# Rescheduling the FFN hidden-block turn: DMA store and load split apart, copies into hid_t moved later, y_s given a new home

A Trainium2 kernel in raw Bass, reviewed for correctness before it was run.

## The reference

~~~python
import jax, jax.numpy as jnp
from jax import lax
import numpy as np
D_MODEL = 2048
BATCH = 1
SEQ = 256
DEPTH = 1
MLA_HEADS = 16
MLA_QK_DIM = 128
MLA_V_DIM = 128
MLA_Q_RANK = 512
MLA_KV_RANK = 256
IDX_HEADS = 16
IDX_DIM = 64
IDX_TOPK_MAX = 256
Q_BLOCK = 128
GLA_HEADS = 4
GLA_KEY_DIM = D_MODEL // 2
GLA_VAL_DIM = D_MODEL
GLA_GATE_RANK = 16
GLA_GATE_TAU = 16.0
GLA_CHUNK = 64
FFN_HIDDEN = -(-8 * D_MODEL // (3 * 256)) * 256
N_MIXERS = 2
DEEPNORM_ALPHA = (2 * DEPTH) ** 0.25
DEEPNORM_BETA = (8 * DEPTH) ** -0.25
NORM_EPS = 1e-5
kernel_name = "hybrid_dsa_gla_deepnorm"
def _rms_norm(x, g):
    xf = x.astype(jnp.float32)
    y = xf * lax.rsqrt(jnp.mean(xf * xf, axis=-1, keepdims=True) + NORM_EPS)
    return (y * g.astype(jnp.float32)).astype(x.dtype)
def _layer_norm(x, g, b):
    xf = x.astype(jnp.float32)
    mu = jnp.mean(xf, axis=-1, keepdims=True)
    var = jnp.mean(jnp.square(xf - mu), axis=-1, keepdims=True)
    y = (xf - mu) * lax.rsqrt(var + NORM_EPS)
    return (y * g.astype(jnp.float32) + b.astype(jnp.float32)).astype(x.dtype)
def _swiglu(x, w_gate, w_up, w_down):
    return (jax.nn.silu(x @ w_gate) * (x @ w_up)) @ w_down
def _dsa_mixer(x, w_in, q_norm, kv_norm, w_uq, w_qidx, w_uk, w_uv, w_out):
    B, S, _ = x.shape
    topk = min(IDX_TOPK_MAX, S // 4)
    n_blocks = S // Q_BLOCK
    proj = x @ w_in
    c_q, c_kv, k_idx, w_idx = jnp.split(
        proj, [MLA_Q_RANK, MLA_Q_RANK + MLA_KV_RANK, MLA_Q_RANK + MLA_KV_RANK + IDX_DIM], axis=-1)
    c_q = _rms_norm(c_q, q_norm)
    c_kv = _rms_norm(c_kv, kv_norm)
    key_pos = jnp.arange(S)
    w_scale = IDX_HEADS ** -0.5
    d_scale = IDX_DIM ** -0.5
    attn_scale = MLA_QK_DIM ** -0.5
    def block(i):
        start = i * Q_BLOCK
        q_pos = start + jnp.arange(Q_BLOCK)
        cq = lax.dynamic_slice_in_dim(c_q, start, Q_BLOCK, axis=1)
        wq = lax.dynamic_slice_in_dim(w_idx, start, Q_BLOCK, axis=1)
        q_i = (cq @ w_qidx).reshape(B, Q_BLOCK, IDX_HEADS, IDX_DIM)
        logits = jnp.einsum('bqhd,bsd->bqhs', q_i, k_idx).astype(jnp.float32) * d_scale
        score = jnp.einsum('bqh,bqhs->bqs', wq.astype(jnp.float32) * w_scale, jax.nn.relu(logits))
        causal = key_pos[None, :] <= q_pos[:, None]
        score = jnp.where(causal[None], score, -jnp.inf)
        _, sel = lax.top_k(score, topk)
        valid = sel <= q_pos[None, :, None]
        kv_sel = jax.vmap(lambda c, ix: c[ix])(c_kv, sel)
        q = (cq @ w_uq).reshape(B, Q_BLOCK, MLA_HEADS, MLA_QK_DIM)
        q_lat = jnp.einsum('bqhd,hdr->bqhr', q, w_uk)
        s = jnp.einsum('bqhr,bqkr->bqhk', q_lat, kv_sel).astype(jnp.float32) * attn_scale
        s = jnp.where(valid[:, :, None, :], s, -jnp.inf)
        p = jax.nn.softmax(s, axis=-1).astype(x.dtype)
        o_lat = jnp.einsum('bqhk,bqkr->bqhr', p, kv_sel)
        return jnp.einsum('bqhr,hrv->bqhv', o_lat, w_uv)
    o = lax.map(block, jnp.arange(n_blocks))
    o = o.transpose(1, 0, 2, 3, 4).reshape(B, S, MLA_HEADS * MLA_V_DIM)
    return o @ w_out
def _gla_mixer(x, w_in, w_gk_up, b_gk, head_norm, w_out):
    B, S, _ = x.shape
    H = GLA_HEADS
    dk = GLA_KEY_DIM // H
    dv = GLA_VAL_DIM // H
    C = GLA_CHUNK
    n = S // C
    proj = x @ w_in
    q, k, v, r, g_lr = jnp.split(
        proj, [GLA_KEY_DIM, 2 * GLA_KEY_DIM, 2 * GLA_KEY_DIM + GLA_VAL_DIM,
               2 * GLA_KEY_DIM + 2 * GLA_VAL_DIM], axis=-1)
    log_a = jax.nn.log_sigmoid((g_lr @ w_gk_up + b_gk).astype(jnp.float32)) / GLA_GATE_TAU
    def to_chunks(t, d):
        return t.astype(jnp.float32).reshape(B, n, C, H, d).transpose(1, 0, 3, 2, 4)
    qc = to_chunks(q, dk) * (dk ** -0.5)
    kc = to_chunks(k, dk)
    vc = to_chunks(v, dv)
    gc = to_chunks(log_a, dk)
    tri = jnp.tril(jnp.ones((C, C), dtype=bool))
    def step(state, inp):
        qi, ki, vi, gi = inp
        b = jnp.cumsum(gi, axis=2)
        b_last = b[:, :, -1:, :]
        q_e = qi * jnp.exp(b)
        k_e = ki * jnp.exp(-b)
        intra = jnp.where(tri, jnp.einsum('bhik,bhjk->bhij', q_e, k_e), 0.0)
        o = jnp.einsum('bhik,bhkv->bhiv', q_e, state) + jnp.einsum('bhij,bhjv->bhiv', intra, vi)
        k_dec = ki * jnp.exp(b_last - b)
        state = jnp.exp(b_last[:, :, 0, :])[..., None] * state + jnp.einsum('bhjk,bhjv->bhkv', k_dec, vi)
        return state, o
    state0 = jnp.zeros((B, H, dk, dv), jnp.float32)
    _, o = lax.scan(step, state0, (qc, kc, vc, gc))
    o = o.transpose(1, 0, 3, 2, 4).reshape(B, S, H, dv)
    o = _rms_norm(o, head_norm).reshape(B, S, GLA_VAL_DIM).astype(x.dtype)
    return (o * jax.nn.silu(r)) @ w_out
def setup_inputs(seed: int = 0) -> dict:
    key = jax.random.key(seed)
    ks = iter(jax.random.split(key, 64))
    def nrm(shape, scale):
        return jax.random.normal(next(ks), shape, jnp.float32) * scale
    def gain(n):
        return 1.0 + nrm((n,), 0.02)
    D, F = D_MODEL, FFN_HIDDEN
    beta = DEEPNORM_BETA
    inp = {"x": nrm((BATCH, SEQ, D), 1.0)}
    inp["l0_w_in"] = nrm((D, MLA_Q_RANK + MLA_KV_RANK + IDX_DIM + IDX_HEADS), D ** -0.5)
    inp["l0_q_norm"] = gain(MLA_Q_RANK)
    inp["l0_kv_norm"] = gain(MLA_KV_RANK)
    inp["l0_w_uq"] = nrm((MLA_Q_RANK, MLA_HEADS * MLA_QK_DIM), MLA_Q_RANK ** -0.5)
    inp["l0_w_qidx"] = nrm((MLA_Q_RANK, IDX_HEADS * IDX_DIM), MLA_Q_RANK ** -0.5)
    inp["l0_w_uk"] = nrm((MLA_HEADS, MLA_QK_DIM, MLA_KV_RANK), MLA_KV_RANK ** -0.5)
    inp["l0_w_uv"] = nrm((MLA_HEADS, MLA_KV_RANK, MLA_V_DIM), MLA_KV_RANK ** -0.5)
    inp["l0_w_out"] = nrm((MLA_HEADS * MLA_V_DIM, D), beta * (MLA_HEADS * MLA_V_DIM) ** -0.5)
    inp["l0_ln1_g"] = gain(D)
    inp["l0_ln1_b"] = nrm((D,), 0.02)
    inp["l0_ffn_gate"] = nrm((D, F), D ** -0.5)
    inp["l0_ffn_up"] = nrm((D, F), D ** -0.5)
    inp["l0_ffn_down"] = nrm((F, D), beta * F ** -0.5)
    inp["l0_ln2_g"] = gain(D)
    inp["l0_ln2_b"] = nrm((D,), 0.02)
    inp["l1_w_in"] = nrm((D, 2 * GLA_KEY_DIM + 2 * GLA_VAL_DIM + GLA_GATE_RANK), D ** -0.5)
    inp["l1_w_gk_up"] = nrm((GLA_GATE_RANK, GLA_KEY_DIM), GLA_GATE_RANK ** -0.5)
    inp["l1_b_gk"] = nrm((GLA_KEY_DIM,), 0.1)
    inp["l1_head_norm"] = gain(GLA_VAL_DIM // GLA_HEADS)
    inp["l1_w_out"] = nrm((GLA_VAL_DIM, D), beta * GLA_VAL_DIM ** -0.5)
    inp["l1_ln1_g"] = gain(D)
    inp["l1_ln1_b"] = nrm((D,), 0.02)
    inp["l1_ffn_gate"] = nrm((D, F), D ** -0.5)
    inp["l1_ffn_up"] = nrm((D, F), D ** -0.5)
    inp["l1_ffn_down"] = nrm((F, D), beta * F ** -0.5)
    inp["l1_ln2_g"] = gain(D)
    inp["l1_ln2_b"] = nrm((D,), 0.02)
    return inp
def reference(x,
              l0_w_in, l0_q_norm, l0_kv_norm, l0_w_uq, l0_w_qidx, l0_w_uk, l0_w_uv, l0_w_out,
              l0_ln1_g, l0_ln1_b, l0_ffn_gate, l0_ffn_up, l0_ffn_down, l0_ln2_g, l0_ln2_b,
              l1_w_in, l1_w_gk_up, l1_b_gk, l1_head_norm, l1_w_out,
              l1_ln1_g, l1_ln1_b, l1_ffn_gate, l1_ffn_up, l1_ffn_down, l1_ln2_g, l1_ln2_b):
    layers = (
        ((l0_w_in, l0_q_norm, l0_kv_norm, l0_w_uq, l0_w_qidx, l0_w_uk, l0_w_uv, l0_w_out),
         (l0_ln1_g, l0_ln1_b, l0_ffn_gate, l0_ffn_up, l0_ffn_down, l0_ln2_g, l0_ln2_b)),
        ((l1_w_in, l1_w_gk_up, l1_b_gk, l1_head_norm, l1_w_out),
         (l1_ln1_g, l1_ln1_b, l1_ffn_gate, l1_ffn_up, l1_ffn_down, l1_ln2_g, l1_ln2_b)),
    )
    for i in range(DEPTH):
        mix_p, (ln1_g, ln1_b, w_gate, w_up, w_down, ln2_g, ln2_b) = layers[i]
        if i % N_MIXERS == 0:
            m = _dsa_mixer(x, *mix_p)
        else:
            m = _gla_mixer(x, *mix_p)
        x = _layer_norm(DEEPNORM_ALPHA * x + m, ln1_g, ln1_b)
        x = _layer_norm(DEEPNORM_ALPHA * x + _swiglu(x, w_gate, w_up, w_down), ln2_g, ln2_b)
    return x
_drawn_inputs = setup_inputs
def setup_inputs(seed=0):
    import zlib
    import numpy as np
    out = dict(_drawn_inputs(seed))
    spreads = {}
    factors = {'l0_q_norm': 5.219,
     'l0_kv_norm': 8.0,
     'l0_ln1_g': 2.674,
     'l0_ln1_b': 2.734,
     'l0_ln2_g': 2.791,
     'l0_ln2_b': 2.75}
    for name, (base, spread) in spreads.items():
        noise = np.random.default_rng([zlib.crc32(name.encode()), seed]).standard_normal(out[name].shape)
        drawn = base * np.exp(spread * noise) if base else spread * noise
        out[name] = __import__('jax').numpy.asarray(drawn.astype(out[name].dtype))
    for name, factor in factors.items():
        out[name] = (out[name] * factor).astype(out[name].dtype)
    return out
~~~

## The kernel before

This version passed the check below.

Parts that the change does not touch are left out, as marked.

~~~python
from contextlib import ExitStack
import numpy as np
import concourse.bass as bass
from concourse import mybir
F32 = mybir.dt.float32
F32R = mybir.dt.float32r
ACT = mybir.ActivationFunctionType
ALU = mybir.AluOpType
AX = mybir.AxisListType
P = 128
D = 2048
S = 256
TOK = S // P
KD = D // P
Q_RANK = 512
KV_RANK = 256
IDX_DIM = 64
IDX_HEADS = 16
HEADS = 16
HD = 128
TOPK = min(256, S // 4)
FFN = 5632
KF = FFN // P
ALPHA = 2.0 ** 0.25
EPS = 1e-5
ATTN_SCALE = HD ** -0.5
IDX_SCALE = (IDX_HEADS ** -0.5) * (IDX_DIM ** -0.5)
W_IN = Q_RANK + KV_RANK + IDX_DIM + IDX_HEADS
KQ = Q_RANK // P
KV = KV_RANK // P
GH = 4
GROUPS = HEADS // GH
KEYS = S + P
MASKED = 1e30
NOT_CAUSAL = -3.0e38
TAKEN = -3.4e38
NOT_TAKEN = -3.2e38
RAW_ELEMS = 2048
HALF = RAW_ELEMS // 2
RING = 4
IN_COLS = S + W_IN
IN_SLOTS = 7
IN_RING = 3
IN_HELD = 6
IN_CUT = S + Q_RANK
IN_EARLY = 2
HIGH_FIRST = 4
IN_SPLITS = KD + HIGH_FIRST
WARM = 4
TURN_AT = 2
TURN_OUT = (4, 5, 6, 7)
R_QIDX = IN_SPLITS // 2
R_GROUP = 12
R_OUT = R_GROUP + 2 * GROUPS
R_FFN = R_OUT + KD
R_DOWN = R_FFN + 2 * KF
POOL_NORM = HEADS - GH
EARLY = 6
TILE_AFTER = (6, 10)
PIECE_OF = {s: s + EARLY for s in range(4 * GROUPS - EARLY)}
MORE = range(2 * R_GROUP + 4, 2 * R_GROUP + 8)
SPLIT_OF = {s: 2 * R_GROUP + 10 + s for s in range(10)}
SPLIT_OF.update({13: 2 * R_OUT + 4, 15: 2 * R_OUT + 5, 17: 2 * R_OUT + 6, 18: 2 * R_OUT + 7})
RELU = 3
CHUNKS = D // 512
LAST_PARTS = ((0, 0, 512), (1, 0, 512), (2, 0, 256), (2, 256, 512))
GC = 512
COL_GROUPS = D // GC
OUT_K = HALF // GC
OUT_HALVES = KD // OUT_K
M_PIECE = (1, 1, 2, 2)
M_PER_GROUP = sum(M_PIECE)
M_GROUP = 4
M_OUT = M_GROUP + GROUPS * M_PER_GROUP
M_DOWN = M_OUT + COL_GROUPS
# ... lines 76 to 78 left out
FC = 2 * P
TILES = FFN // FC
TILE_HALVES = KD // 2
GU_EARLY = 5
T1_CHUNKS = (2, 3, 0, 1)
T1_HALVES = (4, 5, 6, 7, 0, 1, 2, 3)
USED_FFN = KD - 1 + (OUT_HALVES - 1) * COL_GROUPS
USED_DOWN = USED_FFN + 3 + (TILE_HALVES - 1) * (TILES - 1)
PAIRS = TILES // 2
BLOCKS = 3
PAIR_K = 2 * BLOCKS
PLAIN = (KD - PAIR_K) // 2
PLAIN_SLOTS = 4
P1, P5, P6, P7, P2, P3, P4 = range(7)
def ffn_sequence():
    steps = []
    for p in range(1, PAIRS):
        for product, end in zip((P1, P5, P6, P7), range(1, PLAIN)):
            steps += [(p, "two", product), (p, "third", product), (p - 1, "second", end)]
        steps += [(p, part, product) for product in (P2, P3) for part in ("two", "third")]
        steps += [(p, "first", 0), (p, "two", P4), (p, "third", P4)]
        steps += [(p, "first", n) for n in range(1, PLAIN)] + [(p, "second", 0)]
    steps += [(PAIRS - 1, "second", n) for n in range(1, PLAIN)]
    return tuple(steps)
FFN_STEPS = ffn_sequence()
HID_AT = 2
BLOCK_MOVES = 4 * 16
V_FFN = 2 * R_FFN
HALVES_1 = TILE_HALVES - PLAIN + 1
V_PAIRS = V_FFN + TILE_HALVES + HALVES_1
V_DOWN = V_PAIRS + len(FFN_STEPS)
V_OF = {step: V_PAIRS + n for n, step in enumerate(FFN_STEPS)}
FFN_ENDS = tuple(sorted([V_OF[p, "second", PLAIN - 1] for p in range(PAIRS)]
                        + [V_OF[p, "first", PLAIN - 1] for p in range(1, PAIRS)]))
USED_PAIRS = USED_FFN + 3 + HALVES_1
Q_FACTOR = ("a11", "s1", "s2", "s3", "a12", "s4", "a22")
DOWN_QUADS = (0, 2, 4, 6, 8, 10, 12)
DOWN_PAIRS = 2
# ... lines 117 to 119 left out
Q_BLOCK = (B11, B21, B11, B22, B12, B11, B21)
Q_SUM = {2: T1, 4: T3, 5: T2, 6: T4}
PRODUCTS = 7
FOLDS = 8
REST = ((18, 19), (20, 21)), ((14, 15), (16, 17), (18, 19), (20, 21))
def down_plan():
    slots, units = [], []
    def slot(pair, kind, tiles):
        slots.append((pair, kind, tiles))
        return len(slots) - 1
    for pair in range(DOWN_PAIRS):
        between = [1, 3, 5, 7, 9, 11, 13]
# ... lines 132 to 137 left out
        steps = []
        for q, (tile, other) in enumerate(zip(DOWN_QUADS, between)):
            b, c = slot(pair, "both", (tile,)), slot(pair, "both", (other,))
            product = [(pair, b, Q_BLOCK[n], 1, ("product", q, n)) for n in range(PRODUCTS)]
# ... lines 142 to 150 left out
DOWN_SLOTS, DOWN_UNITS = down_plan()
RING_BLOCKS = 2 * RING
LAST_LATE = RING
LAST_TURN = 5
LAST_HID = 13
def ring_places():
    widths = [1 if kind == "third" else 2 for _, kind, _ in FFN_STEPS]
    widths += [unit[3] for unit in DOWN_UNITS[:len(DOWN_UNITS) - LAST_LATE]]
    at, places, before = 0, {}, {}
    held = {x: V_PAIRS - RING + x // 2 for x in range(RING_BLOCKS)}
# ... lines 161 to 167 left out
PLACES, BEFORE = ring_places()
FREED = {v: min(w for w in BEFORE if BEFORE[w] >= v) for v in range(V_PAIRS, V_DOWN)}
SLOT_FIRST = tuple(min(u for u, unit in enumerate(DOWN_UNITS) if unit[1] == b) for b in range(len(DOWN_SLOTS)))
SLOT_LAST = tuple(max(u for u, unit in enumerate(DOWN_UNITS) if unit[1] == b) for b in range(len(DOWN_SLOTS)))
LAST_OF = tuple(max(u for u, unit in enumerate(DOWN_UNITS) if unit[0] == pair and unit[4][0] == "plain"
                    and unit[4][2] == col) for pair in range(DOWN_PAIRS) for col in range(2))
FIRST_REST = tuple(min(u for u, unit in enumerate(DOWN_UNITS) if unit[0] == pair
                       and DOWN_SLOTS[unit[1]][1] == f"n{col + 1}") for pair in range(DOWN_PAIRS) for col in range(2))
LAST_PRODUCT = tuple(max(u for u, unit in enumerate(DOWN_UNITS) if unit[0] == pair and unit[4][0] == "product")
                     for pair in range(DOWN_PAIRS))
PAIR_FIRST = (0, FIRST_REST[1] + 2 * len(REST[0]))
FIRST_N2 = tuple(min(u for u, unit in enumerate(DOWN_UNITS) if unit[0] == 1 and unit[4][0] == kind and unit[4][2] == n)
                 for kind, n in (("product", 3), ("plain", 1)))
AFTER_IN = {R_QIDX: IN_SPLITS - 3, R_QIDX + 1: IN_SPLITS - 2, R_QIDX + 2: IN_SPLITS, R_QIDX + 3: IN_SPLITS}
# ... lines 182 to 187 left out
def layer_kernel(nc, a):
    ctx = ExitStack()
    with ctx:
        def sb(name, shape, dt=F32):
            return ctx.enter_context(nc.sbuf_tensor(name, shape, dt))
        def sem(name):
            return ctx.enter_context(nc.semaphore(name))
# ... lines 195 to 198 left out
        act_t = sb("act_t", [P, KD, 2, S], F32R)
        base_r = nc.sbuf_base
        hid_t = sb("hid_t", [P, KF, 2, S], F32R)
        base_x = nc.sbuf_base
        xn = sb("xn", [P, TOK, D])
        sb("s_rest", [P, len(DOWN_QUADS) * 2 * 3 * P + 2 * 4 * 2 * P - TOK * D])
        s_gate = nc.alloc_sbuf_tensor_at("s_gate", [P, 2, 4, 2, P], F32R, offset=base_x)
        s_t = nc.alloc_sbuf_tensor_at("s_t", [P, len(DOWN_QUADS), 2, 3, P], F32R, offset=base_x + 2 * 4 * 2 * P * 4)
        s_sum = nc.alloc_sbuf_tensor_at("s_sum", [P, len(DOWN_QUADS), 2, 3, P], F32, offset=base_x + 2 * 4 * 2 * P * 4)
        ident = sb("ident", [P, P])
        diag = sb("diag", [P, P])
        hid = sb("hid", [P, 2, TOK, FC])
        base_t = nc.sbuf_base
        turned = sb("turned", [P, 4, 2, 2, TOK, 32])
        y_s = nc.alloc_sbuf_tensor_at("y_s", [P, 2 * FC], F32, offset=base_t)
        stats = sb("stats", [P, TOK, COL_GROUPS * 6])
        small = sb("small", [P, 28])
        def at(base):
            offset = [base]
            def place(name, shape, dt=F32):
                t = nc.alloc_sbuf_tensor_at(name, shape, dt, offset=offset[0])
                offset[0] += int(np.prod(shape[1:])) * 4
                return t
            return place
# ... lines 223 to 232 left out
        in_lo = place("in_lo", [P, IN_RING, IN_COLS], F32R)
        place = at(base_r)
        held_hi = place("held_hi", [P, IN_HELD, IN_COLS], F32R)
        held_lo = place("held_lo", [P, IN_HELD, IN_COLS], F32R)
        place = at(base_a)
        out_hi = place("out_hi", [P, RING, HALF], F32R)
        out_lo = place("out_lo", [P, RING, HALF], F32R)
        place = at(base_r + HEADS * 2 * S * 4)
        gu_hi = place("gu_hi", [P, GU_EARLY, HALF], F32R)
        gu_lo = place("gu_lo", [P, GU_EARLY, HALF], F32R)
        place = at(base_r)
        down_hi = place("down_hi", [P, RING, HALF], F32R)
        down_lo = place("down_lo", [P, RING, HALF], F32R)
        place = at(base_r)
        o_t = place("o_t", [P, HEADS, 2, S], F32R)
        relu = place("relu", [P, RELU, KEYS])
# ... lines 249 to 251 left out
        v_b = place("v_b", [P, TOK, GH * HD])
        place = at(base_r)
        more_hi = place("more_hi", [P, 4, HALF], F32R)
        more_lo = place("more_lo", [P, 4, HALF], F32R)
        place = at(base_r + 2 * IN_HELD * IN_COLS * 4)
        PROJ = Q_RANK + KV_RANK + 2 * IDX_DIM + IDX_HEADS
        proj = place("proj", [P, TOK, PROJ])
# ... lines 259 to 261 left out
        qidx_t = place("qidx_t", [P, IDX_HEADS * IDX_DIM // P, S])
        sq = place("sq", [P, Q_RANK])
        not_causal = place("not_causal", [P, KEYS])
        masked = place("masked", [P, P])
        rms_g = place("rms_g", [P, KQ + KV])
        ln1_rows = at(base_r + (KF * 2 * S - 2 * D) * 4)("ln1_rows", [P, 2, D])
        place = at(base_r + (KF * 2 * S - 2 * D) * 4)
        s_third = place("s_third", [P, 2, 4, P], F32R)
        third_raw = place("third_raw", [P, RAW_ELEMS])
        local = place("local", [P, 4, 2, 2, TOK, 32])
        x1_t = at(base_r)("x1_t", [P, BLOCKS, 2, S])
        g_sum = nc.alloc_sbuf_tensor_at("g_sum", [P, 4, BLOCKS, P], F32, offset=base_t - TOK * FC * 4)
        quad_1 = at(base_r + RAW_ELEMS * 4)("quad_1", [P, BLOCKS, RAW_ELEMS])
        place = at(base_a)
        x1 = place("x1", [P, TOK, D])
        ln2_rows = place("ln2_rows", [P, 2, D])
        ssq = small[:, 0:4]
        rms_v = small[:, 4:8]
        rstd4 = small[:, 8:12]
# ... lines 281 to 289 left out
        acc = ctx.enter_context(nc.psum_tensor("acc", [P, 4, 512], F32))
        tp = ctx.enter_context(nc.psum_tensor("tp", [P, 4, 512], F32))
# ... lines 292 to 351 left out
        xt_full = sem("xt_full")
        xt_hi = sem("xt_hi")
        xt_lo = sem("xt_lo")
        out_begun = sem("out_begun")
        ffn_full = sem("ffn_full")
        ffn_sig = sem("ffn_sig")
        ffn_hid = sem("ffn_hid")
        local_done = sem("local_done")
        blocks_stored = sem("blocks_stored")
        blocks_out = nc.dram_tensor("hid_blocks", (P, 4, 256), F32, kind="Internal").ap()
        ffn_turned = sem("ffn_turned")
        ffn_hi = sem("ffn_hi")
        ffn_lo = sem("ffn_lo")
        plain_full = [sem(f"plain_full{i}") for i in range(PLAIN_SLOTS)]
        quad_full = [sem(f"quad_full{i}") for i in range(BLOCKS)]
        g_step = sem("g_step")
        g_hi = sem("g_hi")
        g_lo = sem("g_lo")
        t1_done = sem("t1_done")
# ... lines 371 to 375 left out
        y_added = sem("y_added")
        s_step = sem("s_step")
        s_hi = sem("s_hi")
        s_lo = sem("s_lo")
# ... lines 380 to 404 left out
        def hid_of(p, x):
            tiles = hid_flat[:, p * 8 * S:(p + 1) * 8 * S].rearrange("p (i c x s) -> p i c x s", i=2, c=2, x=2)
            return tiles[:, :, :, x, :]
        def hid_blocks(p, x):
            return hid_of(p, x).rearrange("p i c (t n s) -> p (i c) t n s", t=TOK, n=4)
        turned_blocks = turned[:].rearrange("p n i c t s -> p (i c) t n s")
# ... lines 411 to 418 left out
        def plain_index(p, tile, n):
            return 2 * PLAIN * (p - 1) + (n if tile == "first" else PLAIN + n)
        def plain_raw(m):
            n = m % PLAIN_SLOTS
            return raw[:, n // 2, n % 2 * HALF:(n % 2 + 1) * HALF]
        def two(p, block):
# ... lines 425 to 466 left out
        def _(sp):
            def load(r, slot, dst_elems, src):
                sp.wait_ge(lo_done, AFTER_IN.get(r, 2 * r - 6) if isinstance(r, int) else 2 * r - 6)
                sp.dma_start(raw[:, slot, 0:dst_elems], src).then_inc(raw_full[slot], 16)
            for k in range(IN_EARLY):
                sp.dma_start(raw_in[:, k, 0:IN_CUT], a["x_w"][k][:, 0:IN_CUT]).then_inc(in_first[k], 16)
                sp.dma_start(raw_in[:, k, IN_CUT:IN_COLS], a["x_w"][k][:, IN_CUT:IN_COLS]).then_inc(in_full[k], 16)
            for k in range(IN_EARLY, KD):
                if k >= IN_SLOTS:
                    sp.wait_ge(lo_done, in_parts(k - IN_SLOTS)[-1][0] + 1)
                sp.dma_start(raw_in[:, k % IN_SLOTS, :], a["x_w"][k]).then_inc(in_full[k % IN_SLOTS], 16)
            def rows(dst, first, full):
                for n in range(2):
                    row = a["ln_rows"][first + n:first + n + 1, :].broadcast_to([P, D])
                    sp.dma_start(dst[:, n, :], row).then_inc(full, 16)
            for n in range(2):
                load(R_QIDX + n, (R_QIDX + n) % RING, RAW_ELEMS, a["w_qidx"][n])
# ... lines 484 to 498 left out
            def load_quad(p, q):
                if p == 1:
                    sp.wait_ge(acc_full, M_OUT + COL_GROUPS)
                    dst = quad_1[:, q, :]
                else:
                    sp.wait_ge(lo_done, V_OF[p - 1, "two" if q < 2 else "third", P4] + 1)
                    dst = raw[:, 2 + q, :] if q < 2 else third_raw[:]
                sp.dma_start(dst, w_pairs[p - 1][:, q * RAW_ELEMS:(q + 1) * RAW_ELEMS]).then_inc(quad_full[q], 16)
            def load_plain(p, n):
                m = 2 * PLAIN * (p - 1) + n
                if m < PLAIN_SLOTS:
                    sp.wait_ge(lo_done, V_FFN + TILE_HALVES + m + 1)
                else:
                    before = divmod(m - PLAIN_SLOTS, 2 * PLAIN)
                    tile, h = divmod(before[1], PLAIN)
                    sp.wait_ge(lo_done, V_OF[before[0] + 1, ("first", "second")[tile], h] + 1)
                e0 = BLOCKS * RAW_ELEMS + n * HALF
                sp.dma_start(plain_raw(m), w_pairs[p - 1][:, e0:e0 + HALF]).then_inc(plain_full[m % PLAIN_SLOTS], 16)
            def load_down(b):
                if b < 2:
                    sp.wait_ge(lo_done, V_OF[PAIRS - 1, "two", P4] + 1)
                elif b < RING:
                    sp.wait_ge(lo_done, V_OF[PAIRS - 1, "second", PLAIN - 3 + 2 * (b - 2)] + 1)
                else:
                    sp.wait_ge(down_lo_done, SLOT_LAST[b - RING] + 1)
                sp.dma_start(raw[:, down_slot(b), :], a["w_down"][b]).then_inc(raw_full[down_slot(b)], 16)
            def turn_out(p):
                sp.wait_ge(local_done, p + 1)
                sp.dma_start(blocks_out[:], local[:].rearrange("p b c i t s -> p b (c i t s)")).then_inc(blocks_stored, 16)
            def turn_back(p):
                sp.wait_ge(blocks_stored, 16 * (p + 1))
                for b in range(4):
                    dst = turned[32 * b:32 * b + 32, :, :, :, :, :].rearrange("p n c i t s -> p n (c i t s)")
                    sp.dma_start(dst, blocks_out.rearrange("(n p) b e -> b p n e", n=4)[b]).then_inc(ffn_turned, 16)
            def move_blocks(p):
                turn_out(p)
                turn_back(p)
            x1_rows = a["out"].rearrange("(t p) d -> p t d", p=P)
            load_tile(0)
            for q in range(2):
                load_quad(1, q)
            load_tile(1)
            load_quad(1, 2)
            sp.wait_ge(x1_done, TOK * CHUNKS)
            sp.dma_start(x1_rows, xn[:]).then_inc(x1_stored, 16)
            for n in range(PLAIN_SLOTS):
                load_plain(1, n)
            for p in range(1, PAIRS):
                for n in range(PLAIN_SLOTS if p == 1 else 0, 2 * PLAIN):
                    load_plain(p, n)
                    if n in (PLAIN, PLAIN + 1) and p == PAIRS - 1:
                        load_down(n - PLAIN)
                    if n == PLAIN_SLOTS and p < PAIRS - 1:
                        load_quad(p + 1, 0)
                        load_quad(p + 1, 1)
                    if n == PLAIN_SLOTS + 1:
                        if p < PAIRS - 1:
                            load_quad(p + 1, 2)
                        move_blocks(p - 1)
            for b in range(2, RING):
                load_down(b)
            sp.wait_ge(ffn_full, TILES)
            sp.wait_ge(x1_stored, 16)
            sp.dma_start(x1[:], x1_rows).then_inc(x1_back, 16)
            move_blocks(PAIRS - 1)
            for b in range(RING, 2 * RING):
                load_down(b)
            rows(ln2_rows, 2, ln2_rows_full)
            for b in range(2 * RING, len(DOWN_SLOTS)):
                load_down(b)
            def store(n, t, c, c0=0, c1=512):
                sp.wait_ge(y_done, n)
                sp.dma_start(a["out"][t * P:(t + 1) * P, c * 512 + c0:c * 512 + c1],
                             x1[:, t, c * 512 + c0:c * 512 + c1]).then_inc(out_done, 16)
            for c in range(CHUNKS):
                store(c + 1, 0, c)
            store(CHUNKS + 1, 1, CHUNKS - 1)
            for n, (c, c0, c1) in enumerate(LAST_PARTS):
                store(CHUNKS + 2 + n, 1, c, c0, c1)
            sp.wait_ge(out_done, 16 * (CHUNKS + 1 + len(LAST_PARTS)))
        @block.scalar
        def _(act):
# ... lines 581 to 584 left out
            def hi_in(k):
                slot = k % IN_SLOTS
                for v, c0, c1 in in_parts(k):
# ... lines 588 to 591 left out
                    if k < KD - IN_HELD:
                        if k >= IN_RING:
                            act.wait_ge(pe_used, k - IN_RING + 1)
                        dst = in_hi[:, k % IN_RING, c0:c1]
                    else:
                        dst = held_hi[:, k - KD + IN_HELD, c0:c1]
                    act.activation(dst, raw_in[:, slot, c0:c1], ACT.Copy).then_inc(hi_done, 1)
            def hi_static(v):
                r, half = divmod(v, 2)
# ... lines 601 to 604 left out
                act.activation(split_place(v)[0][:, v % RING, :], raw[:, r % RING, half * HALF:(half + 1) * HALF],
                               ACT.Copy).then_inc(hi_done, 1)
            def take(m, dst):
                act.wait_ge(acc_full, m + 1)
                src = acc[:, m % 4, :]
                if len(dst.shape) == 3:
                    src = src.rearrange("p (n s) -> p n s", s=S)
                act.activation(dst, src, ACT.Copy).then_inc(taken, 1)
            def take_qidx(m):
                take(m, qidx_t[:, 2 * m:2 * m + 2, :])
# ... lines 615 to 627 left out
            for half in range(2):
                hi_static(2 * R_QIDX + half)
            def square(n, src, width):
                if n > 0:
                    act.wait_ge(ssq_done, n)
# ... lines 633 to 725 left out
            with act.Fori(1, COL_GROUPS - 1) as g:
                for h in range(OUT_HALVES):
                    out_half(h, g)
            def hi_static_to(dst, used, r, half):
                if half == 0:
                    act.wait_ge(raw_full[r % RING], 16 * fills(r))
                if used is not None:
                    act.wait_ge(*used)
                act.activation(dst, raw[:, r % RING, half * HALF:(half + 1) * HALF], ACT.Copy).then_inc(hi_done, 1)
            for h in range(OUT_HALVES):
                r = R_OUT + RING * (COL_GROUPS - 1) + h // 2
# ... lines 737 to 746 left out
            def turned_hi(t, n):
                c = T1_CHUNKS[n] if t == 1 else n
                act.wait_ge(xt_full, CHUNKS * t + n + 1)
                src = tp[:, c, :].rearrange("p (k s) -> p k s", s=P)
                act.activation(act_t[:, 4 * c:4 * c + 4, 0, t * P:(t + 1) * P], src, ACT.Copy).then_inc(xt_hi, 1)
            def late_hi(h):
                hi_static_to(w_hi[:, h % RING, :], used_out(COL_GROUPS - 1, h), R_FFN + h // 2, h % 2)
# ... lines 754 to 766 left out
            def silu_step(i):
# ... lines 768 to 770 left out
                if i > 1:
                    act.wait_ge(local_done, i // 2)
                act.activation(hid[:, i % 2, :, :], banks_of(i)[:, :, 0:FC], ACT.Silu).then_inc(ffn_sig, 1)
            def hid_hi(p):
                act.wait_ge(ffn_turned, BLOCK_MOVES * (p + 1))
                if p < len(DOWN_QUADS):
                    act.wait_ge(s_step, 4 * p + 2)
                act.activation(hid_blocks(p, 0), turned_blocks, ACT.Copy).then_inc(ffn_hi, 1)
            def hi_1(h):
                used = used_ffn(0, h + RING) if h < RING else used_ffn(1, h - RING)
# ... lines 781 to 786 left out
            SOURCE = {P1: B11, P5: B11, P6: B11, P7: B12, P2: B21, P3: B22, P4: B21}
# ... lines 788 to 800 left out
            def hi_step(p, kind, n):
                v = V_OF[p, kind, n]
                if kind in ("two", "third"):
                    sum_wait(p, kind, n)
# ... lines 805 to 817 left out
                else:
                    m = plain_index(p, kind, n)
                    act.wait_ge(plain_full[m % PLAIN_SLOTS], 16 * (m // PLAIN_SLOTS + 1))
                    act.wait_ge(*used_step(BEFORE[v]))
                    act.activation(ring_hi[:, ring(v, 2)], plain_raw(m), ACT.Copy).then_inc(hi_done, 1)
            def before_hi(v):
                for p in range(1, PAIRS):
                    first, second = banks_of(2 * p), banks_of(2 * p + 1)
                    for n, dst, sign in ((P1, first[:, 0, :], 1.0), (P6, second[:, 0, :], -1.0),
                                         (P7, first[:, 1, :], 1.0)):
                        if v == FREED[V_OF[p, "third", n]]:
                            if n == P1:
                                act.wait_ge(ffn_hid, 2 * p - 1)
                            act.wait_ge(*used_step(V_OF[p, "third", n]))
                            act.activation(dst, second[:, 1, :], ACT.Copy, scale=sign).then_inc(seeded, 1)
                    if v == V_OF[p, "two", P4]:
                        act.wait_ge(*used_step(V_OF[p, "third", P5]))
                        act.wait_ge(ffn_lo, p - 1)
                        if p > 1:
                            act.wait_ge(s_step, 4 * min(p - 1, len(DOWN_QUADS)))
                        act.activation(y_s[:], tp[:, 2, :], ACT.Copy).then_inc(y_taken, 1)
                for i, end in enumerate(FFN_ENDS):
                    if v == FREED[end]:
                        silu_step(1 + i)
            for h in range(HALVES_1):
                hi_1(h)
                if h == 3:
                    silu_step(0)
            for p, kind, n in FFN_STEPS:
                before_hi(V_OF[p, kind, n])
                hi_step(p, kind, n)
                if (p, kind, n) == (0, "second", 1):
                    gate_sums_hi()
                if (kind, n) == ("second", HID_AT) and p > 0:
                    hid_hi(p - 1)
                if (kind, n) == ("third", P5) and 2 <= p < len(DOWN_QUADS) + 2:
                    q = p - 2
                    act.wait_ge(s_step, 4 * q + 4)
                    act.activation(s_t[:, q, 0, :, :], s_sum[:, q, 1, :, :], ACT.Copy).then_inc(s_hi, 1)
            def down_hi_unit(u):
                _, b, block, width, what = DOWN_UNITS[u]
                if u == SLOT_FIRST[b]:
                    act.wait_ge(raw_full[down_slot(b)], 16 * down_fill(b))
                if what[0] == "product" and what[2] in Q_SUM:
                    act.wait_ge(t_done, 4 * (len(DOWN_QUADS) * DOWN_UNITS[u][0] + what[1]) + Q_SUM[what[2]] + 1)
                before = BEFORE.get(V_DOWN + u, V_DOWN + FIRST_REST[2] - 1)
                act.wait_ge(*(used_step(before) if before < V_DOWN else used_unit(before - V_DOWN)))
                act.activation(unit_parts(u)[0], block_of(b, block, width), ACT.Copy).then_inc(down_hi_done, 1)
            for u in range(len(DOWN_UNITS)):
                if V_DOWN + u == FREED[V_DOWN - 1]:
                    silu_step(TILES - 1)
                down_hi_unit(u)
                if u == LAST_HID:
                    hid_hi(PAIRS - 1)
                for pair in range(DOWN_PAIRS):
                    if u == FIRST_REST[2 * pair] + 2:
# ... lines 874 to 885 left out
        def _(dve):
# ... lines 887 to 972 left out
            for n in range(TOPK // 8):
# ... lines 974 to 976 left out
                for t, cols in blocks:
                    dve.max(top8[:, t, :], src[:, cols]).then_inc(top_step, 1)
                for t, cols in blocks:
                    dve.wait_ge(top_step, 4 * n + t + 1)
                    dve.match_replace(work[:, cols], top8[:, t, :], src[:, cols], TAKEN).then_inc(top_step, 1)
            dve.wait_ge(top_step, 4 * (TOPK // 8))
            dve.tensor_scalar(key_bias[:], work[:], NOT_TAKEN, MASKED, ALU.is_gt, ALU.mult).then_inc(bias_raw, 1)
# ... lines 984 to 1028 left out
            def residual(x, g, t, m0, n0, scale):
# ... lines 1030 to 1037 left out
                dve.bn_stats(stats[:, t, 6 * g:6 * g + 6], part).then_inc(stat_done, 1)
            def lo_to(dst, src_hi, v, slot, half, n=HALF):
                dve.wait_ge(hi_done, v + 1)
                dve.tensor_tensor(dst, raw[:, slot, half * HALF:half * HALF + n], src_hi,
# ... lines 1042 to 1069 left out
            def centre(x, t, c, rows_, scaled):
                part = x[:, t, c * 512:(c + 1) * 512]
                src = acc[:, 3, :] if (t, c) == (1, 3) else part
                dve.scalar_tensor_tensor(out=part, in0=src, scalar=mean_var[:, 2 * t:2 * t + 1],
                                         in1=rows_[:, 0, c * 512:(c + 1) * 512], op0=ALU.subtract,
                                         op1=ALU.mult).then_inc(scaled, 1)
# ... lines 1076 to 1129 left out
            turned_lo(1, 2)
            turned_lo(1, 3)
            def gate_up(i):
                dve.wait_ge(ffn_sig, i + 1)
                dve.tensor_tensor(hid[:, i % 2, :, :], hid[:, i % 2, :, :], banks_of(i)[:, :, FC:2 * FC],
                                  ALU.mult).then_inc(ffn_hid, 1)
            def turn_hid(p):
                dve.wait_ge(ffn_hid, 2 * p + 2)
                if p > 0:
                    dve.wait_ge(ffn_turned, BLOCK_MOVES * p)
                for i in range(2):
                    dst = local[:, :, i, :, :, :].rearrange("p b c t s -> p t c b s")
                    src = hid[:, i, :, :].rearrange("p t (c b s) -> p t c b s", c=2, b=4)
                    last = dve.transpose(dst, src)
                last.then_inc(local_done, 1)
            def hid_lo(p):
                dve.wait_ge(ffn_hi, p + 1)
                dve.tensor_tensor(hid_blocks(p, 1), turned_blocks, hid_blocks(p, 0), ALU.subtract).then_inc(ffn_lo, 1)
            LOW_OF = {P1: B11, P5: B11, P6: B11, P7: B12, P2: B21, P3: B22, P4: B21}
            def lo_step(p, kind, n):
                v = V_OF[p, kind, n]
                dve.wait_ge(hi_done, v + 1)
                if kind == "two":
# ... lines 1153 to 1159 left out
                else:
                    cols, h = ring(v, 2), HALVES_1 + n - 1
                    src = plain_raw(plain_index(p, kind, n)) if p > 0 else \
                        raw[:, h // 2, h % 2 * HALF:(h % 2 + 1) * HALF]
                    dve.tensor_tensor(ring_lo[:, cols], src, ring_hi[:, cols], ALU.subtract).then_inc(lo_done, 1)
            def sum_1(p, kind):
                part = two if kind == "two" else third
# ... lines 1167 to 1172 left out
                dve.tensor_tensor(part(p, B11), part(p, B11), part(p, B22), ALU.add).then_inc(t2_done, 1)
            def sum_4(p, kind):
                part = two if kind == "two" else third
                dve.wait_ge(t2_done, 2 * (p - 1) + (1 if kind == "two" else 2))
                dve.tensor_tensor(part(p, B21), part(p, B11), part(p, B21), ALU.add).then_inc(t4_done, 1)
            def before_lo(v):
                for i, end in enumerate(FFN_ENDS):
                    if v == FREED[end]:
                        gate_up(1 + i)
                for p in range(1, PAIRS):
                    if v == V_OF[p, "second", HID_AT] + 1:
                        hid_lo(p - 1)
            def add_y(p):
                second = banks_of(2 * p + 1)
                dve.wait_ge(y_taken, p)
                dve.wait_ge(*used_step(V_OF[p, "third", P3]))
                dve.tensor_tensor(second[:, 0, :], y_s[:], second[:, 0, :], ALU.add).then_inc(y_added, 1)
                dve.wait_ge(seeded, 3 * p)
                dve.tensor_tensor(second[:, 1, :], y_s[:], second[:, 1, :], ALU.subtract).then_inc(y_added, 1)
            for h in range(HALVES_1):
                lo_loop(V_FFN + TILE_HALVES + h, h % 2, h // 2)
                if h == 3:
                    gate_up(0)
            for p, kind, n in FFN_STEPS:
                before_lo(V_OF[p, kind, n])
                lo_step(p, kind, n)
                if (kind, n) == ("third", P1):
                    sum_1(p, "two")
                    sum_1(p, "third")
                if (kind, n) == ("second", 1) and p < PAIRS - 1:
                    sum_3(p + 1, "two")
                    sum_3(p + 1, "third")
                if n == P5 and kind in ("two", "third"):
                    sum_2(p, kind)
                if n == P2 and kind in ("two", "third"):
                    sum_4(p, kind)
                if (kind, n) == ("first", 1):
                    add_y(p)
                    turn_hid(p - 1)
            def down_lo_unit(u):
                _, b, block, width, _ = DOWN_UNITS[u]
                hi_, lo_ = unit_parts(u)
                dve.wait_ge(down_hi_done, u + 1)
                dve.tensor_tensor(lo_, block_of(b, block, width), hi_, ALU.subtract).then_inc(down_lo_done, 1)
            def t_sum(u):
                pair, b, _, _, (_, q, n) = DOWN_UNITS[u]
                if n >= 4:
                    return
                dst, x, y = ((B11, B11, B12), (B12, B12, B22), (B11, B11, B22), (B21, B11, B21))[n]
                if n == 3:
                    dve.wait_ge(t_done, 4 * (len(DOWN_QUADS) * pair + q) + 3)
                dve.tensor_tensor(block_of(b, dst), block_of(b, x), block_of(b, y), ALU.add).then_inc(t_done, 1)
            product_1, y, product_6, product_7 = (tp[:, n, :] for n in range(4))
            u2, u3 = (hid[:, n, :, :].rearrange("p t f -> p (t f)") for n in range(2))
# ... lines 1227 to 1249 left out
            def down_residual(g, t):
                residual(x1, g, t, M_DOWN, TOK * COL_GROUPS, 1.0)
            for u in range(len(DOWN_UNITS)):
                if V_DOWN + u == FREED[V_DOWN - 1]:
                    gate_up(TILES - 1)
                if u == LAST_HID + 1:
                    hid_lo(PAIRS - 1)
                down_lo_unit(u)
                if DOWN_UNITS[u][4][0] == "product":
                    t_sum(u)
                if u == LAST_TURN:
                    turn_hid(PAIRS - 1)
                for pair in range(DOWN_PAIRS):
                    rest = u - FIRST_REST[2 * pair]
# ... lines 1264 to 1304 left out
        def _(pool):
# ... lines 1306 to 1352 left out
            def factor_sums(q):
                s2, s3, s4 = (s_sum[:, q, 1, n, :].rearrange("p (n s) -> p n s", n=4) for n in (S2, S3, S4))
                pool.wait_ge(ffn_turned, BLOCK_MOVES * (q + 1))
                pool.tensor_tensor(s3, a11, a21, ALU.subtract).then_inc(s_step, 1)
                pool.wait_ge(s_step, 4 * q + 1)
                pool.tensor_tensor(a21, a21, a22, ALU.subtract).then_inc(s_step, 1)
                pool.wait_ge(s_step, 4 * q + 2)
                pool.tensor_tensor(s2, a21, a11, ALU.subtract).then_inc(s_step, 1)
                pool.wait_ge(s_step, 4 * q + 3)
                pool.tensor_tensor(s4, a12, s2, ALU.add).then_inc(s_step, 1)
            def factor_low(q):
                pool.wait_ge(s_hi, q + 1)
# ... lines 1365 to 1379 left out
        def _(pe):
# ... lines 1381 to 1721 left out
            for p, kind, n in FFN_STEPS:
                if kind in ("two", "third"):
                    pair_product(p, kind, n)
                elif p == 0:
                    pe.wait_ge(lo_done, V_OF[p, kind, n] + 1)
                    half_1(HALVES_1 + n - 1, ring(V_OF[p, kind, n], 2))
                else:
# ... lines 1729 to 1755 left out
            def down_waits(u):
                pair, _, _, _, what = DOWN_UNITS[u]
                if u == 0:
                    pe.wait_ge(ffn_lo, PAIRS - 1)
                    pe.wait_ge(ffn_hid, TILES - 1)
                    pe.wait_ge(s_lo, len(DOWN_QUADS))
                if u == 4:
                    pe.wait_ge(ffn_hid, TILES)
                if u == FIRST_REST[0] + len(REST[0]):
                    pe.wait_ge(ffn_lo, PAIRS)
                if u == PAIR_FIRST[1]:
                    pe.wait_ge(fold_done, FOLDS)
# ... lines 1768 to 1795 left out
_OUT = ((1, S, D), "float32")
def kernel(**inputs):
# ... lines 1798 to 1832 left out
    for name, value in arrays.items():
        value = np.ascontiguousarray(value)
        feed["in_" + name] = value
        aps[name] = nc.dram_tensor("in_" + name, value.shape, mybir.dt.from_np(value.dtype),
                                   kind="ExternalInput").ap()
    aps["out"] = nc.dram_tensor("out_0", (S, D), F32, kind="ExternalOutput").ap()
# ... lines 1839 to 1842 left out
~~~

## The change

The FFN hidden tiles are transposed in 32×32 blocks into `local`, bounced through DRAM into `turned`, and split into high and low parts in `hid_t`. The change separates the DRAM store from the load back, so that the sync queue loads weights while the store lands. It moves `hid_hi` and `hid_lo` later, to a point where their data should already be present. `y_s` moves from `turned` to the space of `local`.

~~~diff
--- before.py
+++ after.py
@@ -100,9 +100,10 @@
         steps += [(p, "first", n) for n in range(1, PLAIN)] + [(p, "second", 0)]
     steps += [(PAIRS - 1, "second", n) for n in range(1, PLAIN)]
     return tuple(steps)
 FFN_STEPS = ffn_sequence()
-HID_AT = 2
+HID_AT = 1
+LAST_HID_AT = 4
 BLOCK_MOVES = 4 * 16
 V_FFN = 2 * R_FFN
 HALVES_1 = TILE_HALVES - PLAIN + 1
 V_PAIRS = V_FFN + TILE_HALVES + HALVES_1
@@ -209,9 +210,8 @@
         diag = sb("diag", [P, P])
         hid = sb("hid", [P, 2, TOK, FC])
         base_t = nc.sbuf_base
         turned = sb("turned", [P, 4, 2, 2, TOK, 32])
-        y_s = nc.alloc_sbuf_tensor_at("y_s", [P, 2 * FC], F32, offset=base_t)
         stats = sb("stats", [P, TOK, COL_GROUPS * 6])
         small = sb("small", [P, 28])
         def at(base):
             offset = [base]
@@ -267,8 +267,9 @@
         ln1_rows = at(base_r + (KF * 2 * S - 2 * D) * 4)("ln1_rows", [P, 2, D])
         place = at(base_r + (KF * 2 * S - 2 * D) * 4)
         s_third = place("s_third", [P, 2, 4, P], F32R)
         third_raw = place("third_raw", [P, RAW_ELEMS])
+        y_s = nc.alloc_sbuf_tensor_at("y_s", [P, 2 * FC], F32, offset=base_r + KF * 2 * S * 4 - 8 * P * 4)
         local = place("local", [P, 4, 2, 2, TOK, 32])
         x1_t = at(base_r)("x1_t", [P, BLOCKS, 2, S])
         g_sum = nc.alloc_sbuf_tensor_at("g_sum", [P, 4, BLOCKS, P], F32, offset=base_t - TOK * FC * 4)
         quad_1 = at(base_r + RAW_ELEMS * 4)("quad_1", [P, BLOCKS, RAW_ELEMS])
@@ -357,9 +358,9 @@
         ffn_sig = sem("ffn_sig")
         ffn_hid = sem("ffn_hid")
         local_done = sem("local_done")
         blocks_stored = sem("blocks_stored")
-        blocks_out = nc.dram_tensor("hid_blocks", (P, 4, 256), F32, kind="Internal").ap()
+        blocks_out = nc.dram_tensor("hid_blocks", (P, 4, 8 * 32), F32, kind="Internal").ap()
         ffn_turned = sem("ffn_turned")
         ffn_hi = sem("ffn_hi")
         ffn_lo = sem("ffn_lo")
         plain_full = [sem(f"plain_full{i}") for i in range(PLAIN_SLOTS)]
@@ -521,19 +522,22 @@
                     sp.wait_ge(lo_done, V_OF[PAIRS - 1, "second", PLAIN - 3 + 2 * (b - 2)] + 1)
                 else:
                     sp.wait_ge(down_lo_done, SLOT_LAST[b - RING] + 1)
                 sp.dma_start(raw[:, down_slot(b), :], a["w_down"][b]).then_inc(raw_full[down_slot(b)], 16)
-            def turn_out(p):
+            def blocks_store(p):
                 sp.wait_ge(local_done, p + 1)
-                sp.dma_start(blocks_out[:], local[:].rearrange("p b c i t s -> p b (c i t s)")).then_inc(blocks_stored, 16)
-            def turn_back(p):
+                if p > 0:
+                    sp.wait_ge(ffn_turned, BLOCK_MOVES * p)
+                sp.dma_start(blocks_out, local[:].rearrange("p b c i t s -> p b (c i t s)")).then_inc(blocks_stored, 16)
+            def blocks_load(p):
                 sp.wait_ge(blocks_stored, 16 * (p + 1))
+                if p > 0:
+                    sp.wait_ge(ffn_lo, p)
+                    sp.wait_ge(s_step, 4 * min(p, len(DOWN_QUADS)))
+                src = blocks_out.rearrange("(n p) b e -> b p n e", n=4)
                 for b in range(4):
                     dst = turned[32 * b:32 * b + 32, :, :, :, :, :].rearrange("p n c i t s -> p n (c i t s)")
-                    sp.dma_start(dst, blocks_out.rearrange("(n p) b e -> b p n e", n=4)[b]).then_inc(ffn_turned, 16)
-            def move_blocks(p):
-                turn_out(p)
-                turn_back(p)
+                    sp.dma_start(dst, src[b]).then_inc(ffn_turned, 16)
             x1_rows = a["out"].rearrange("(t p) d -> p t d", p=P)
             load_tile(0)
             for q in range(2):
                 load_quad(1, q)
@@ -553,17 +557,23 @@
                         load_quad(p + 1, 1)
                     if n == PLAIN_SLOTS + 1:
                         if p < PAIRS - 1:
                             load_quad(p + 1, 2)
-                        move_blocks(p - 1)
+                    if n == PLAIN_SLOTS + 2:
+                        blocks_store(p - 1)
+                    if n == 2 * PLAIN - 1:
+                        blocks_load(p - 1)
             for b in range(2, RING):
                 load_down(b)
             sp.wait_ge(ffn_full, TILES)
             sp.wait_ge(x1_stored, 16)
             sp.dma_start(x1[:], x1_rows).then_inc(x1_back, 16)
-            move_blocks(PAIRS - 1)
-            for b in range(RING, 2 * RING):
+            for b in range(RING, RING + 2):
                 load_down(b)
+            blocks_store(PAIRS - 1)
+            for b in range(RING + 2, 2 * RING):
+                load_down(b)
+            blocks_load(PAIRS - 1)
             rows(ln2_rows, 2, ln2_rows_full)
             for b in range(2 * RING, len(DOWN_SLOTS)):
                 load_down(b)
             def store(n, t, c, c0=0, c1=512):
@@ -831,11 +841,10 @@
                             act.wait_ge(*used_step(V_OF[p, "third", n]))
                             act.activation(dst, second[:, 1, :], ACT.Copy, scale=sign).then_inc(seeded, 1)
                     if v == V_OF[p, "two", P4]:
                         act.wait_ge(*used_step(V_OF[p, "third", P5]))
-                        act.wait_ge(ffn_lo, p - 1)
                         if p > 1:
-                            act.wait_ge(s_step, 4 * min(p - 1, len(DOWN_QUADS)))
+                            act.wait_ge(blocks_stored, 16 * (p - 1))
                         act.activation(y_s[:], tp[:, 2, :], ACT.Copy).then_inc(y_taken, 1)
                 for i, end in enumerate(FFN_ENDS):
                     if v == FREED[end]:
                         silu_step(1 + i)
@@ -847,10 +856,12 @@
                 before_hi(V_OF[p, kind, n])
                 hi_step(p, kind, n)
                 if (p, kind, n) == (0, "second", 1):
                     gate_sums_hi()
-                if (kind, n) == ("second", HID_AT) and p > 0:
-                    hid_hi(p - 1)
+                if (kind, n) == ("first", HID_AT) and p > 1:
+                    hid_hi(p - 2)
+                if (p, kind, n) == (PAIRS - 1, "second", LAST_HID_AT):
+                    hid_hi(PAIRS - 2)
                 if (kind, n) == ("third", P5) and 2 <= p < len(DOWN_QUADS) + 2:
                     q = p - 2
                     act.wait_ge(s_step, 4 * q + 4)
                     act.activation(s_t[:, q, 0, :, :], s_sum[:, q, 1, :, :], ACT.Copy).then_inc(s_hi, 1)
@@ -1135,9 +1146,9 @@
                                   ALU.mult).then_inc(ffn_hid, 1)
             def turn_hid(p):
                 dve.wait_ge(ffn_hid, 2 * p + 2)
                 if p > 0:
-                    dve.wait_ge(ffn_turned, BLOCK_MOVES * p)
+                    dve.wait_ge(blocks_stored, 16 * p)
                 for i in range(2):
                     dst = local[:, :, i, :, :, :].rearrange("p b c t s -> p t c b s")
                     src = hid[:, i, :, :].rearrange("p t (c b s) -> p t c b s", c=2, b=4)
                     last = dve.transpose(dst, src)
@@ -1178,11 +1189,8 @@
             def before_lo(v):
                 for i, end in enumerate(FFN_ENDS):
                     if v == FREED[end]:
                         gate_up(1 + i)
-                for p in range(1, PAIRS):
-                    if v == V_OF[p, "second", HID_AT] + 1:
-                        hid_lo(p - 1)
             def add_y(p):
                 second = banks_of(2 * p + 1)
                 dve.wait_ge(y_taken, p)
                 dve.wait_ge(*used_step(V_OF[p, "third", P3]))
@@ -1205,11 +1213,15 @@
                 if n == P5 and kind in ("two", "third"):
                     sum_2(p, kind)
                 if n == P2 and kind in ("two", "third"):
                     sum_4(p, kind)
-                if (kind, n) == ("first", 1):
+                if (kind, n) == ("first", HID_AT):
                     add_y(p)
                     turn_hid(p - 1)
+                    if p > 1:
+                        hid_lo(p - 2)
+                if (p, kind, n) == (PAIRS - 1, "second", LAST_HID_AT):
+                    hid_lo(PAIRS - 2)
             def down_lo_unit(u):
                 _, b, block, width, _ = DOWN_UNITS[u]
                 hi_, lo_ = unit_parts(u)
                 dve.wait_ge(down_hi_done, u + 1)
~~~

## The check

The check is the build for the chip, then a run in the instruction-level simulator with its race detector on. The run must end, and the outputs must be finite and agree with the reference within bounds. The ways it can end:

A. it passes
B. a data race: two accesses to the same memory (SBUF, PSUM or DRAM) that nothing orders, a PSUM bank conflict among them
C. a semaphore race: a wait that different increments can meet, or an increment or clear that is not ordered with a wait and can change what the wait sees
D. deadlock or hang: instructions wait on each other for ever, whether the build finds the cycle, the simulator stops, or the run times out
E. NaN or inf turns up in an output or on the way
F. wrong values: finite, but they differ from the reference by more than the check allows
G. a read of memory that was never written or still holds another tile's data, or an access out of bounds
H. the build refuses the kernel: no space, an operand or instruction that the hardware rules do not allow, or a check of the builder such as low-precision accumulation
I. the chip stops the program with an error

## The review, before the run

Numbers used: `PAIRS` = 11, `PLAIN` = 5, `TILES` = 22. Iteration p runs its two/third products interleaved with second(p-1) 1..4. Then come first(p) 0, two/third P4, first 1..4 and second 0.

**Placement of `y_s`.** `s_third` (1024 elements), `third_raw` (2048) and `local` (1024) fill the last 4096 elements of `hid_t`. Offset `- 8 * P * 4` is exactly the start of `local`, so `y_s` covers its first 512 elements and does not touch `third_raw`.
- ACT writes `y_s` for p after `blocks_stored` ≥ 16(p-1), so store p-2 has finished reading `local`.
- DVE reads it in `add_y(p)`, and `turn_hid(p-1)` then overwrites `local` on the same engine. This is only a write after a read in program order. The passing code already does that: `down_lo_unit` reads B11 and `t_sum` then writes it.
- For p = 1 the earlier tenant is `ln1_rows`. Its readers precede the transposes of x1 that ACT has already consumed.

**`turned`.** `blocks_load(p)` waits `ffn_lo` ≥ p, which covers `hid_lo(p-1)` and, through it, `hid_hi(p-1)`. It also waits `s_step` ≥ 4·min(p, 7), which covers the Pool reads and the in-place a21. Its readers wait for all 64 counts of the four DMAs. This follows the Trainium skill's DMA page, where only the full increment means the data landed.

**`blocks_out` in DRAM.** The store waits `ffn_turned` ≥ 64p, so the previous load is complete. The load waits `blocks_stored` ≥ 16(p+1).

**`local`.** `turn_hid(p)` waits `blocks_stored` ≥ 16p in place of the stronger `ffn_turned` wait. That is sufficient, because only the store reads `local`.

**Counts.**
- `hid_hi` and `hid_lo` run for 0..8 at first(2..10) 1, for 9 at (10, second, 4), and for 10 at down units 13 and 14. That is eleven each, in order.
- PE needs `ffn_lo` ≥ 10 at unit 0, which is met.
- Store k+1 cannot be issued until `turn_hid(k+1)` has passed its wait on store k. ACT's wait comes before `y_taken`, hence before the next increment. No semaphore wait is ambiguous.

**Hang in the main loop.**
- In iteration p, SP stores p-1 after the load that waits for first 2, and `turn_hid(p-1)` comes at first 1. It loads back after second 0.
- `hid_lo(p-2)`, which that load needs, comes at first 1 and depends on load p-2 from iteration p-1.
- ACT's `s_step` ≥ 4q+4 at (q+2, third, P5) needs load q, gated by the low step of (q+1, second, 0). That is several steps earlier.

**Overlays in `hid_t`.** Every `hid_hi` but the last moves later. `hid_hi(9)` overwrites `s_third` and part of `third_raw`. By then `hi_step(10, second, 4)` has waited for a use after the last third product. `hid_hi(10)` overwrites `local` only after its store and load are complete.

**Least trusted place.** In the tail, `blocks_load(PAIRS - 1)` now follows `load_down(4..7)`, which wait for `SLOT_LAST[0..3] + 1`. ACT stops at unit 13 for that load. If slots 0..3 were two quads and their neighbours, 18 units would be needed before it and the kernel would hang.

The plan is partly hidden. `REST[0]` omits tiles 14–17 in pair 0, and the only room for four more tiles is the omitted block before the quad loop. Four tiles therefore take the first four slots and units 0..7. PE's wait for tile 21's banks is at unit 4, before the first product. `load_down(7)` then needs unit 7 at most, `turn_hid(10)` runs at unit 5, and unit 13 is safe.

**Shapes and numerics.** The DRAM shape is unchanged at 4×256. The rearranges and the arithmetic are the same.

Chances: A 0.86, B 0.04, C 0.02, D 0.05, E 0.005, F 0.015, G 0.005, H 0.005, I 0.
Forecast: A

## The result

The version failed with a data race.

~~~text
RaceCondition: Single-core race (core 0)
WRITE(local_90) without proper synchronization with prior op READ(y_s_89) which is DVE instruction #335, but this WRITE is only synchronized with DVE instructions through #329.
Prior Instruction I-3223 : DVE TensorTensor wait:S[seeded]>=3 out=[dt.float32@acc_set+512:[[2048, 128], [1, 512]]] in=[dt.float32@y_s_89_set:[[512, 128], [1, 512]], dt.float32@acc_set+512:[[2048, 128], [1, 512]]] op=AluOpType.subtract  update:S[y_added]++1
Current Instruction I-3225 : DVE StreamTranspose wait:S[ffn_hid]>=2 out=[dt.float32@local_90_set:[[1024, 128], [32, 2], [64, 2], [256, 4], [1, 32]]] in=[dt.float32@hid_set:[[1024, 128], [1, 512]]] 
~~~

## The repair

A later version passed the same check. Against the failing version:

~~~diff
--- before.py
+++ after.py
@@ -1142,18 +1142,19 @@
             turned_lo(1, 3)
             def gate_up(i):
                 dve.wait_ge(ffn_sig, i + 1)
                 dve.tensor_tensor(hid[:, i % 2, :, :], hid[:, i % 2, :, :], banks_of(i)[:, :, FC:2 * FC],
                                   ALU.mult).then_inc(ffn_hid, 1)
             def turn_hid(p):
                 dve.wait_ge(ffn_hid, 2 * p + 2)
                 if p > 0:
                     dve.wait_ge(blocks_stored, 16 * p)
+                dve.wait_ge(y_added, 2 * min(p + 1, PAIRS - 1))
                 for i in range(2):
                     dst = local[:, :, i, :, :, :].rearrange("p b c t s -> p t c b s")
                     src = hid[:, i, :, :].rearrange("p t (c b s) -> p t c b s", c=2, b=4)
                     last = dve.transpose(dst, src)
                 last.then_inc(local_done, 1)
             def hid_lo(p):
                 dve.wait_ge(ffn_hi, p + 1)
                 dve.tensor_tensor(hid_blocks(p, 1), turned_blocks, hid_blocks(p, 0), ALU.subtract).then_inc(ffn_lo, 1)
             LOW_OF = {P1: B11, P5: B11, P6: B11, P7: B12, P2: B21, P3: B22, P4: B21}
@@ -1210,21 +1211,21 @@
                 if (kind, n) == ("second", 1) and p < PAIRS - 1:
                     sum_3(p + 1, "two")
                     sum_3(p + 1, "third")
                 if n == P5 and kind in ("two", "third"):
                     sum_2(p, kind)
                 if n == P2 and kind in ("two", "third"):
                     sum_4(p, kind)
                 if (kind, n) == ("first", HID_AT):
                     add_y(p)
-                    turn_hid(p - 1)
                     if p > 1:
                         hid_lo(p - 2)
+                    turn_hid(p - 1)
                 if (p, kind, n) == (PAIRS - 1, "second", LAST_HID_AT):
                     hid_lo(PAIRS - 2)
             def down_lo_unit(u):
                 _, b, block, width, _ = DOWN_UNITS[u]
                 hi_, lo_ = unit_parts(u)
                 dve.wait_ge(down_hi_done, u + 1)
                 dve.tensor_tensor(lo_, block_of(b, block, width), hi_, ALU.subtract).then_inc(down_lo_done, 1)
             def t_sum(u):
                 pair, b, _, _, (_, q, n) = DOWN_UNITS[u]
~~~

## Which parts matter

Each of these was run through the same check:

- only the part of the repair at lines 1151 to 1151 (from `for i in range(2):`) of the failing version: passed the check
- only the part of the repair at lines 1219 to 1222 (from `turn_hid(p - 1)`) of the failing version: failed with a data race, as before

## Why

The fault comes from placing `y_s` over `local`: `offset=base_r + KF * 2 * S * 4 - 8 * P * 4` is the first byte of `local`. `y_s` then covers elements 0 to 511 of the 1024 that `local` holds per partition.

On the Vector engine, `add_y(p)` reads `y_s` twice. The next line, `turn_hid(p - 1)`, transposes into `local`. No wait between them covers the second read.

The message gives the trip. The earlier instruction carries `wait:S[seeded]>=3`, which is `3 * p` with p = 1, so it is the subtract of `add_y(1)`. The later one carries `wait:S[ffn_hid]>=2`, which is `2 * p + 2` with p = 0, so it is a transpose of `turn_hid(0)`. The printed output pattern starts at the base of `local`, so it is the i = 0 transpose. It steps 32, 64 and 256 over runs of 32. Inside `y_s` it writes elements 0–127 and 256–383.

At p = 0 `turn_hid` skips its `blocks_stored` wait, and its only wait is on `ffn_hid`. That semaphore is raised by `gate_up`, not by `add_y`. The checker finds order only through Vector instruction #329, while the read is #335. Which instruction #329 is, the message does not say.

Later trips have the same gap. The wait `blocks_stored >= 16 * (p - 1)` that `turn_hid(p - 1)` makes is met by the store of pair p-2, which does not depend on `add_y(p)`. The run stopped at the first pair.

In the version before, `y_s` lay over `turned`. The next writer there was the load back on the sync queue, behind `local_done`. That semaphore is raised by `turn_hid(p - 1)`, which follows `add_y(p)` on the Vector engine, so a semaphore separated reader and writer. The move put both on one engine, side by side, and removed that link.

The repair that matters is `dve.wait_ge(y_added, 2 * min(p + 1, PAIRS - 1))` in `turn_hid`. `add_y` runs for p = 1 to 10 and raises `y_added` twice each time. `turn_hid(p - 1)` therefore waits for 2p, which is both reads of `add_y(p)` complete. For `turn_hid(10)` the clamp gives 20, the last value reached; 22 would never arrive. The increments come from earlier instructions of the same engine, so the wait cannot hang. It is a true ordering of the two accesses, so it cures the fault and does not merely quiet the check. This part alone passed.

Moving `hid_lo(p - 2)` ahead of `turn_hid(p - 1)` does not remove the fault. At p = 1 the guard `if p > 1` skips `hid_lo`, so `turn_hid(0)` still follows `add_y(1)` directly. That part alone failed as before. The split of the store from the load back, the later `hid_hi` and `hid_lo`, and the reordered tail stayed in the version that passed.

One thing is not settled. `down_lo_unit` followed by `t_sum` also reads and then writes block B11 on the Vector engine with no wait between, and versions with that code passed. There the write is elementwise over the block just read. Here a transpose writes in another order through another tensor. Which difference the checker goes by is not shown.

## On a chip

Whether this does harm on a chip is not shown: a `y_s` element overwritten before the subtract reads it would put a wrong value into `second[:, 1, :]`. The Trainium skill's page "VectorE: DVE Perf Modes" says that a next instruction that is not held starts before the pipe has emptied, and that the drain is not a data-visibility fence, but its measurements are of a read after a write, not of a write after a read. Nothing shown measures this pair.

## The review in hindsight

The review found the exact pair and dismissed it: "This is only a write after a read in program order. The passing code already does that: `down_lo_unit` reads B11 and `t_sum` then writes it." So the cause was named, but B was given 0.04.

The step that went wrong was taking one accepted pair as a licence for any write after a read on one engine. The precedent itself exists in the code. What went unchecked was whether the two pairs are alike. `t_sum` rewrites the block elementwise, with the layout just read. `turn_hid` is a transpose through `.rearrange("p b c t s -> p t c b s")`, whose second run of 32 already lands at element 256 of the old `y_s`.

The code also held a warning the other way. In `factor_sums`, Pool reads `a21`, then waits `s_step, 4 * q + 1`, then overwrites `a21`. The second instruction does not read `s3`, so between those two instructions the hazard that wait covers, as far as the printed code shows, is a write after a read on one engine. Asking which wait in `turn_hid(0)` is raised by `add_y(1)` or anything after it would have given the answer: none.

The place it trusted least, the tail loads, held: that order is unchanged in the version that passed. The checks of `turned`, `blocks_out` and the semaphore counts were sound.

## What to carry to other kernels

When a buffer is moved onto another buffer's space, list the new neighbour's next writer and find the wait, chain of waits or explicit drain that orders it after the last read. If reader and writer are now on the same engine, do not count program order as enough: this check refused it for a transpose right behind a read. A wait on the reader's own completion semaphore, clamped to the last value it reaches, ordered the pair here, while moving `hid_lo`, which puts nothing between the two at p = 1, did not.
